# A change to a kernel

A Trainium2 kernel in raw Bass. Each change is traced through the code before it is run; then its result is given, and at the end why.

## The inputs

From the reference program:

~~~python
D_MODEL = 1024
BATCH = 1
SEQ = 512
DEPTH = 1
MEM_LEN = 256
CONV_W = 512
CONV_WIDTH = 3
ATT_HEADS = 8
ATT_DH = 64
ATT_W = ATT_HEADS * ATT_DH
MOBA_BLOCK = 256
MOBA_TOPK = 3
Q_CHUNK = 16
MEM_HEADS = 4
MEM_DH = 128
MEM_W = MEM_HEADS * MEM_DH
NUM_BUCKETS = 32
MAX_EXACT = NUM_BUCKETS // 2
MAX_DISTANCE = 1024
D_FF = 2816
FFN_CONV_WIDTH = 3
N_BRANCHES = 3
RMS_EPS = 1e-6
NEG = -1e30
IN_SPLITS = [CONV_W, CONV_W, CONV_W, ATT_W, ATT_W, ATT_W, MEM_W, D_MODEL, D_MODEL, D_MODEL]
IN_COLS = sum(IN_SPLITS)
IN_OFFSETS = list(np.cumsum(IN_SPLITS)[:-1])
HG_HEADS = 4
HG_DK = 128
HG_DV = 128
HG_WIDTH = HG_HEADS * HG_DV
SA_HEADS = 4
SA_DH = 64
SA_WIDTH = SA_HEADS * SA_DH
MEM_DH_2 = 64
MEM_WIDTH = MEM_HEADS * MEM_DH_2
MIX_WIDTH = HG_WIDTH + SA_WIDTH + MEM_WIDTH
IDX_HEADS = 8
IDX_DH = 64
TOPK_MAX = 256
N_MEM = 256
D_FF_2 = -(-8 * D_MODEL // (3 * 256)) * 256
CHUNK = 64
Q_BLOCK = 128
EPS = 1e-6
IN_WIDTH = sum(IN_SIZES)
f32 = jnp.float32
def setup_inputs(seed=0):
    out = dict(first_inputs(seed))
    for name, value in second_inputs(seed + 1).items():
        if name != "x":
            out[name + "_2"] = value
    return out
def setup_inputs(seed=0):
    import zlib
    import numpy as np
    out = dict(_drawn_inputs(seed))
    spreads = {}
    factors = {'g_mem': 7.573,
     'b_gate': 8.0,
     'ffn_conv_b': 5.857,
     'norm_mix_2': 6.531,
     'norm_mem_2': 41.967,
     'norm_ffn_2': 16.492,
     'hg_out_gain_2': 21.643,
     'sa_q_gain_2': 141.559,
     'sa_k_gain_2': 97.483,
     'mem_q_gain_2': 37.76,
     'mem_k_gain_2': 46.289}
    for name, (base, spread) in spreads.items():
        noise = np.random.default_rng([zlib.crc32(name.encode()), seed]).standard_normal(out[name].shape)
        drawn = base * np.exp(spread * noise) if base else spread * noise
        out[name] = __import__('jax').numpy.asarray(drawn.astype(out[name].dtype))
    for name, factor in factors.items():
        out[name] = (out[name] * factor).astype(out[name].dtype)
    return out
~~~

## The kernel

This version passes the check below. Parts that the changes do not touch are left out, as marked.

~~~python
import math
from contextlib import ExitStack
import numpy as np
import concourse.bass as bass
from concourse import mybir
F32 = mybir.dt.float32
F32R = mybir.dt.float32r
U8 = mybir.dt.uint8
ACT = mybir.ActivationFunctionType
ALU = mybir.AluOpType
AX = mybir.AxisListType
P = 128
D = 1024
KT = D // P
S = 512
TT = S // P
M = 256
MT = M // P
SLOT = 2048
COLS = SLOT // KT
DFF = 2816
FT = DFF // P
HEADS, DH = 8, 64
MHEADS, MDH = 4, 128
NB, NB_EXACT, NB_DIST = 32, 16, 1024
HG, HDK = 4, 128
SAH = 4
# ... lines 28 to 64 left out
PIECES = (0, 2, 4, KT)
# ... lines 66 to 72 left out
LOWS = [("mem", KT), ("x", KT), ("turn_mem", 4), ("turn_att", 4), ("conv", 4), ("merged", KT), ("mem_k2", KT),
        ("ffn", KT),
        ("mem_2", KT), ("x_2", KT), ("turn_mix", KT), ("ffn_2", KT)]
# ... lines 76 to 93 left out
class Slot:
    def __init__(self, bank, before, ready, load, per=0, ready_per=0):
        self.bank, self.before, self.ready, self.load = bank, before, ready, load
        self.per, self.ready_per = per, ready_per
def plan_banks():
    used, told = [0] * 8, [0] * 8
    slot = {}
    def use(key, bank, load=None):
        if load is None:
            told[bank] += 1
        slot[key] = Slot(bank, used[bank], told[bank] if load is None else load + 1, load)
        used[bank] += 1
    def tiles(name, n, banks=(0, 1, 2, 3), first=None, per=1):
        for t in range(n):
            last = first is not None and t % per == per - 1
            use((name, t), banks[t % len(banks)], first + t // per if last else None)
# ... lines 110 to 128 left out
    def attention(kind, n):
        for s in range(n):
            w = UNIT0[kind] + s
            use(("S", w), S_BANKS_2[s % 3] if kind == "mem_2" else S_BANKS[s % 4])
            use(("T", w), T_BANK)
            use(("O", w), O_BANK)
    tiles("mem_k", 4, first=0, per=2)
    tiles("mem_v", 4, (4, 5, 2, 3), first=2, per=2)
    use(("spread", "mem"), 6)
    tiles("qm", 4, first=FIRST["qm"], per=2)
    use(("spread", "x"), 6)
    tiles("bias", 2, (4, 5))
    attention("mem", MHEADS * TT)
    tiles("v", 8, (2, 3), first=FIRST["v"], per=4)
    tiles("turn_mem", 4)
    tiles("q", 4, first=FIRST["q"], per=2)
    tiles("k", 4, first=FIRST["k"], per=2)
    attention("att", HEADS * TT)
    tiles("cc", 4, (2, 3), first=FIRST["cc"], per=2)
    tiles("cv", 4, (2, 3), first=FIRST["cv"], per=2)
    tiles("cb", 4, (2, 3), first=FIRST["cb"], per=2)
# ... lines 150 to 152 left out
    tiles("w_out", KT, first=FIRST["w_out"], per=2)
# ... lines 154 to 157 left out
    tiles("up_second", 4, first=FIRST["up"] + 2, per=2)
# ... lines 159 to 161 left out
    tiles("mem_v2", 2, first=FIRST["mem_v2"], per=2)
# ... lines 163 to 170 left out
    tiles("hf", 4, first=FIRST["hf"], per=2)
    tiles("hq", 4, first=FIRST["hq"], per=2)
# ... lines 173 to 179 left out
    attention("mem_2", 2 * SAH * TT)
    tiles("hi", 8, (2, 3), first=FIRST["hi"], per=4)
    tiles("hg", 8, (2, 3), first=FIRST["hg"], per=4)
# ... lines 183 to 186 left out
    tiles("w_out_2", KT, (4, 5, 0, 1), first=FIRST["w_out_2"], per=2)
# ... lines 188 to 192 left out
class Chain:
    def __init__(self, engine, sem):
        self.engine, self.sem, self.n, self.add = engine, sem, 0, 0
# ... lines 196 to 199 left out
    def enter(self, i, per):
        self.start, self.per, self.add = self.n, per, i * per
    def leave(self, times):
        assert self.n - self.start == self.per, (self.n - self.start, self.per)
        self.n += self.per * (times - 1)
        self.add = 0
def build(nc, A, out):
    slot = plan_banks()
    ctx = ExitStack()
    with ctx:
        base = (nc.sbuf_base + 63) // 64 * 64
        K = 1024
        def at(name, offset, shape, dt=F32):
            return nc.alloc_sbuf_tensor_at(name, [P, *shape], dt, offset=base + offset)
# ... lines 214 to 216 left out
        raw = [at(f"raw{s}", (48 + 8 * s) * K, [SLOT]) for s in range(2)]
        w_hi = [at(f"w_hi{s}", (64 + 8 * s) * K, [SLOT], F32R) for s in range(2)]
        w_lo = [at(f"w_lo{s}", (80 + 8 * s) * K, [SLOT], F32R) for s in range(2)]
# ... lines 220 to 223 left out
        ssq_mem = at("ssq_mem", 102 * K, [M])
# ... lines 225 to 228 left out
        st = at("st", small + 3840, [6, 16])
        mx = at("mx", small + 4224, [8, 4])
        q_root = at("q_root", small + 1280, [2, 2, 16])
        AR = small + 4352
        rms = at("rms", AR + 96 * K, [S])
        for s, own_at in enumerate((40, 56, 44, 0)):
            w_hi.append(at(f"w_hi_own{s}", AR + own_at * K, [SLOT], F32R))
# ... lines 236 to 242 stand in the diff
        x_tok = at("x_tok", AR + 32 * K, [TT, D])
        qm = at("qm", AR + 48 * K, [4, S])
        mk = at("mk", AR + 56 * K, [4, M])
        mv = at("mv", AR + 60 * K, [MT, S])
        q = at("q", AR + 48 * K, [4, S])
        k = at("k", AR + 56 * K, [4, S])
        v = at("v", AR + 64 * K, [TT, S])
# ... lines 250 to 252 left out
        rms_mem = at("rms_mem", AR + 92 * K, [M])
# ... lines 254 to 269 left out
        mem2T = at("mem2T", 32 * K, [KT, M])
        mn2_hi = at("mn2_hi", 40 * K, [KT, M], F32R)
        mn2_lo = at("mn2_lo", AR + 88 * K, [KT, M], F32R)
        mix = at("mix", AR, [TT, D])
        g_tok = [at("g_tok0", AR + 64 * K, [TT, COLS]), at("g_tok1", AR + 26 * K, [TT, COLS])]
        abs_z = at("abs_z", AR + 16 * K, [HG * S])
        km_tok = at("km_tok", AR + 24 * K, [MT, M])
        km_sq = at("km_sq", AR + 40 * K, [MT, M])
        kmT = [at("kmT_even", AR + 26 * K, [2, M]), at("kmT_odd", AR + 24 * K, [2, M])]
        vm = at("vm", AR + 28 * K, [MT, M])
# ... lines 280 to 288 left out
        tok = [at(f"tok{c}", AR + (40 - 20 * c) * K, [TT, M]) for c in range(2)]
        tok_sq = at("tok_sq", AR + 44 * K, [TT, M])
# ... lines 291 to 295 left out
        sv = at("sv", AR + 68 * K, [TT, M])
# ... lines 297 to 303 left out
        th = [at(f"th{s}", AR + (24 + s) * K, [COLS]) for s in range(2)]
# ... lines 305 to 307 left out
        row_m = [at(f"row_m{s}", AR + (40 + s) * K, [M]) for s in range(NLP)]
        row_2 = [at(f"row_2{s}", AR + (72 + 2 * s) * K, [S]) for s in range(NLP)]
        pT_2 = [at(f"pT_2{s}", AR + (46 + 50 * s) * K, [TT, P]) for s in range(2)]
        assert base + AR + 98 * K <= nc.sbuf_usable_end, (base, AR, nc.sbuf_usable_end)
        bank = [ctx.enter_context(nc.psum_tensor(f"bank{b}", [P, 512], F32)) for b in range(8)]
        def sem(name):
            return ctx.enter_context(nc.semaphore(name))
        raw_full = [sem(f"raw_full{s}") for s in range(2)]
        hi_ready = sem("hi_ready")
        lo_ready = sem("lo_ready")
# ... lines 318 to 325 stand in the diff
        x_in = [sem("x_in0"), sem("x_in1")]
        vec_in, const_in, onehot_in = (sem(x_) for x_ in ("vec_in", "const_in", "onehot_in"))
        mem2_in, mask_in = sem("mem2_in"), sem("mask_in")
        set_up = sem("set_up")
        act_step, dve_step = sem("act_step"), sem("dve_step")
        squared = sem("squared")
        summed = sem("summed")
# ... lines 333 to 366 left out
        def turn(key, i=None):
            return slot[key].before if i is None else slot[key].before + slot[key].per * i
        def completion(key, i=None):
            s_ = slot[key]
            value = s_.ready if i is None else s_.ready + s_.ready_per * i
            return (bank_ready[s_.bank] if s_.load is None else w_used), value
# ... lines 373 to 375 left out
        def _(sp):
            def load(n):
                sp.dma_start(raw[n % 2][:, :], A["weights"][n, :, :]).then_inc(raw_full[n % 2], 16)
            def stream(first, last):
                if first % 2:
                    sp.wait_ge(lo_ready, first - 1)
                    load(first)
                    first += 1
                turns = (last - first) // 2
                with sp.Fori(0, turns) as i:
                    for c in range(2):
                        sp.wait_ge(lo_ready, first + c - 1 + 2 * i)
                        sp.dma_start(raw[c][:, :], A["weights"][bass.ds(first + c + 2 * i, 1), :, :]
                                     .rearrange("n p c -> p (n c)")).then_inc(raw_full[c], 16)
                if (last - first) % 2:
                    sp.wait_ge(lo_ready, last - 2)
                    load(last - 1)
            def toeplitz(pair):
                if pair >= 2:
                    sp.wait_ge(neg_max, UNIT0["att"] + 2 * TT * (pair - 1))
                src = A["bias_scratch"]
                for j in range(2):
# ... lines 398 to 424 stand in the diff
            x_half(1)
            sp.wait_ge(lo_ready, 3)
            load(4)
            sp.dma_start(x_tok[:, :, :], A["x_tok"].rearrange("(t p) d -> p t d", p=P)).then_inc(x_tok_in, 16)
            stream(5, FIRST["v"] + 2)
            sp.wait_ge(bank_free[slot["bias", 1].bank], turn(("bias", 1)) + 1)
            sp.dma_start(A["bias_scratch"], bias_row[0:HEADS, :]).then_inc(bias_saved, 16)
            sp.wait_ge(bias_saved, 16)
            toeplitz(0)
            toeplitz(1)
            stream(FIRST["v"] + 2, FIRST["cb"])
            toeplitz(2)
            stream(FIRST["cb"], FIRST["branch"])
# ... lines 438 to 447 stand in the diff
            sp.dma_start(causal[:, :], A["causal"]).then_inc(mask_in, 16)
            stream(FIRST["idx"] + 1, NLOADS)
            for j in range(KT):
                sp.wait_ge(bank_free[j % 4], turn(("down_2", j % 4), j // 4) + 1)
                sp.dma_start(out.rearrange("(k p) t -> k p t", p=P)[j, :, :], x[:, j, :]).then_inc(stored, 16)
            sp.wait_ge(stored, 16 * KT)
        @block.gpsimd
# ... lines 455 to 483 left out
        def _(act):
            link = Chain(act, act_step)
            n = {"sq": 0, "heads": 0, "x": 0}
            def ready(key, i=None):
                act.wait_ge(*completion(key, i))
            def frees(key, ins):
                ins.then_inc(bank_free[slot[key].bank], 1)
            def round_w(m, i=None, per=0):
                if i is None:
                    if m >= NLOADS:
                        return
                    act.wait_ge(raw_full[m % 2], 16 * (m // 2 + 1))
                    if PREVIOUS[m] is not None:
                        act.wait_ge(w_used, PREVIOUS[m] + 1)
                else:
                    act.wait_ge(raw_full[m % 2], 16 * (m // 2 + 1) + 8 * per * i)
                    act.wait_ge(w_used, m - 1 + per * i)
                nc.scalar.activation(w_hi[PLACE[m]][:, :], raw[m % 2][:, :], ACT.Copy).then_inc(hi_ready, 1)
            def squares(src):
                if n["sq"] >= 2:
                    act.wait_ge(summed, n["sq"] - 1)
                nc.scalar.activation(square[n["sq"] % 2][:, 0:src.shape[-1]], src, ACT.Square).then_inc(squared, 1)
                n["sq"] += 1
            def root(width, sem_in, value):
                act.wait_ge(sem_in, value)
                nc.scalar.activation(st[:, 1, 0:width], st[:, 0, 0:width], ACT.Sqrt).then_inc(root_ready, 1)
            def norm_root(name, tokens):
                root(tokens // P, bank_free[7], turn(("sum", name)) + 1)
            def raised(hi, src, gain, j):
                nc.scalar.activation(hi, src, ACT.Copy, scale=vcol(gain, j)).then_inc(rounded, 1)
            def keep_rms(name, dst, tokens=S):
                ready(("spread", name))
                frees(("spread", name), nc.scalar.activation(dst[:, 0:tokens], B(("spread", name))[:, 0:tokens],
                                                             ACT.Copy))
            def tokens_out(name, dst, first=0, count=TT):
                for t in range(first, first + count):
                    ready((name, t))
                    frees((name, t), nc.scalar.activation(dst(t), B((name, t))[:, 0:COLS], ACT.Copy,
                                                          scale=st[:, 5, t % TT:t % TT + 1]))
            def turned(name, tiles, dst, scale=1.0):
                for j in tiles:
                    ready((name, j))
                    nc.scalar.activation(dst(j), B((name, j))[:, :], ACT.Copy, scale=scale).then_inc(rounded, 1)
            def attention(kind, count, between=None):
                rb, tb = (row, pT) if kind in ("mem", "att") else (row_2, pT_2)
                for s in range(count + LAG):
                    if s >= LAG:
                        w = UNIT0[kind] + s - LAG
                        keys = UNITS[w][3]
                        ready(("T", w))
                        if w >= 2:
                            ready(("O", w - 2))
                        frees(("T", w), nc.scalar.activation(
                            tb[w % 2][:, 0:keys // P, :], B(("T", w))[:, 0:keys].rearrange("p (c t) -> p c t", t=P),
                            ACT.Copy))
                    if s < count:
# ... lines 540 to 543 left out
                        if kind == "mem_2":
                            rb = row_m if unit == "mem_2" else row_2
                        src = rb[w % NLP][:, 0:keys]
                        if unit in ("mem", "mem_2"):
                            src = B(("S", w))[:, 0:keys]
                            if w >= NLP:
                                ready(("T", w - NLP))
                        scale = MDH ** -0.5 if kind == "mem" else 1.0
                        if kind == "mem_2":
                            scale = q_root[:, int(unit == "mem_2"), 0, SAH * i + h:SAH * i + h + 1]
# ... lines 554 to 557 left out
            def head_squares(src, dst):
                nc.scalar.activation(dst, src, ACT.Square).then_inc(heads_sq, 1)
            def head_root(width):
                n["heads"] += 1
                root(width, heads_ms, n["heads"])
            def wait_own(key):
                act.wait_ge(bank_free[slot[key].bank], turn(key) + 1)
            act.wait_ge(set_up, 1)
# ... lines 566 to 589 stand in the diff
                raised(h_hi[:, j, :], x[:, j, :], "g_pre_mix", j)
                if j == 3:
                    round_w(3)
                if j == 4:
                    keep_rms("mem", rms_mem, M)
            round_w(4)
            act.wait_ge(x_tok_in, 16)
            token_squares(x_tok, TT, 10)
            act.wait_ge(rms_col, 1)
            for m in range(2):
                for t in (2 * m, 2 * m + 1):
                    ready(("mem_v", t))
                    frees(("mem_v", t), nc.scalar.activation(mv[:, t % 2, m * COLS:(m + 1) * COLS],
                                                             B(("mem_v", t))[:, 0:COLS], ACT.Copy,
                                                             scale=st[:, 5, 8 + t % 2:9 + t % 2]))
            root(TT, mean_ready, 2)
            round_w(FIRST["qm"] + 1)
            keep_rms("x", rms)
            round_w(FIRST["qm"] + 2)
            for t in range(2):
                ready(("bias", t))
                frees(("bias", t), nc.scalar.activation(bias_row[0:HEADS, t * 512:(t + 1) * 512],
                                                        B(("bias", t))[0:HEADS, :], ACT.Copy))
            def value_tiles(s):
                if s % 2 == 0 and 2 <= s <= 16:
                    tokens_out("v", lambda t: v[:, t % 4, t // 4 * COLS:(t // 4 + 1) * COLS], first=s // 2 - 1, count=1)
                if s == 8:
                    round_w(FIRST["q"])
            round_w(FIRST["v"] + 1)
            attention("mem", MHEADS * TT, value_tiles)
            act.wait_ge(bias_saved, 16)
            turned("turn_mem", range(4), lambda j: br_hi[:, 8 + j, :])
            for m in range(5):
                round_w(FIRST["q"] + m + 1)
            def conv_loads(s):
                if s in CONV_STEPS:
                    round_w(FIRST["cc"] + 2 + CONV_STEPS.index(s))
            attention("att", HEADS * TT, conv_loads)
            turned("turn_att", range(4), lambda j: br_hi[:, 4 + j, :])
            for t in range(4):
                wait_own(("cb", t))
                nc.scalar.activation(br_hi[:, t, :], cy[:, t, :], ACT.Copy).then_inc(rounded, 1)
            def merged_hi(j):
                act.wait_ge(merge_add, 4 + 16 + j + 1)
                nc.scalar.activation(br_hi[:, j, :], merged[:, j, :], ACT.Copy).then_inc(rounded, 1)
            def gates(i, last=False):
                for half in range(2):
                    for m in range(3):
                        round_w(FIRST["branch"] + 3 * half + m + 1, i, 6)
                        for t in range(2 * m, 2 * m + 2) if m < 2 else ():
                            c = 8 * half + t
                            act.wait_ge(bank_free[slot["branch", c].bank], turn(("branch", c), i) + 1)
                            nc.scalar.activation(gate[:, t, :], gate[:, t, :], ACT.Sigmoid,
                                                 bias=vec[:, bass.ds(8 * i + (VEC["b_gate"] + 4 * half + t), 1)]
                                                 ).then_inc(gated, 1)
                        if last and half and m == 1:
# ... lines 646 to 652 left out
            for m in range(4):
                round_w((FIRST["w_out"] + m + 1) if m < 3 else FIRST["up"] + 1)
                if m == 2:
                    round_w(FIRST["mem_k2"])
                for j in (2 * m, 2 * m + 1):
                    if j == 5:
                        round_w(FIRST["up"])
                    ready(("w_out", j))
                    squares(B(("w_out", j))[:, :])
                    frees(("w_out", j), nc.scalar.activation(mixed[:, j, :], B(("w_out", j))[:, :], ACT.Copy))
                    if m == 1:
                        act.wait_ge(mem2_in, 16)
                        for c in range(4 * (j % 2), 4 * (j % 2) + 4):
                            raised(mn2_hi[:, c, :], mem2T[:, c, :], "norm_mem_2", c)
            def next_input(gain, j):
                n["x"] += 1
                act.wait_ge(x_ready, n["x"])
                raised(h_hi[:, j, :], x[:, j, :], gain, j)
                squares(x[:, j, :])
            norm_root("mix", S)
            for j in range(KT):
                next_input("g_pre_ffn", j)
                if j == 4:
                    round_w(FIRST["up"] + 2)
            norm_root("ffn", S)
            round_w(FIRST["up"] + 3)
            keep_rms("ffn", rms)
            def up_turn(name, it, i=None):
                for m in range(2):
                    if i is not None:
                        round_w(FIRST["up"] + m + 6, i, 2)
                    elif it:
                        round_w(FIRST["up"] + m + 4)
# ... lines 686 to 699 left out
                for c in range(2):
                    act.wait_ge(prod, 2 * it + (c + 1))
                    nc.scalar.activation(a_hi[:, bass.ds(1024 * it + 512 * c, 512)], y[2 + c][:, :], ACT.Copy
# ... lines 703 to 707 left out
            act.wait_ge(mem2_in, 32)
            for g in range(4):
                for m in range(3):
                    if 3 * g + m + 2 <= 12:
                        round_w(FIRST["down"] + 3 * g + m + 2)
                    if m:
                        j = 2 * g + m - 1
                        raised(mn2_hi[:, j, :], mem2T[:, j, :], "norm_mem_2", j)
                        squares(mem2T[:, j, :])
                for c in range(2) if g == 3 else ():
                    round_w(FIRST["iq"] + c)
                for j in (2 * g, 2 * g + 1):
                    ready(("down", j % 4), j // 4)
                    squares(B(("down", j % 4))[:, :])
                    frees(("down", j % 4), nc.scalar.activation(down[:, j * S:(j + 1) * S], B(("down", j % 4))[:, :],
                                                                ACT.Copy))
            norm_root("down", S + M)
            round_w(FIRST["idx"])
            act.wait_ge(rms_col, 3)
            def memory_out(key, t, bank_cols, dst, last):
                ready(key)
                ins = nc.scalar.activation(dst[:, t, :], B(key)[:, bank_cols], ACT.Copy,
# ... lines 730 to 732 left out
            for t in range(MT):
                memory_out(("mem_k2", 0), t, slice(t * M, (t + 1) * M), km_tok, t == MT - 1)
            for j in range(2):
                next_input("norm_mix_2", j)
            for t in range(MT):
                memory_out(("mem_v2", t), t, slice(0, M), vm, True)
# ... lines 739 to 746 left out
            frees(("iwT", 0), nc.scalar.activation(iwT[0:IDXH, :], B(("iwT", 0))[0:IDXH, :], ACT.Copy))
            ready(("iw", 0))
            act.wait_ge(rms_col, 4)
            for t in range(TT):
                ins = nc.scalar.activation(iw[:, t, :], B(("iw", 0))[:, t * IDXH:(t + 1) * IDXH], ACT.Copy,
                                           scale=st[:, 5, 4 + t:5 + t])
            frees(("iw", 0), ins)
            round_w(FIRST["hf"])
            for odd in range(2):
                rows_ = slice(64 * odd, 64 * odd + 64)
                for f in range(2):
                    ready(("turn_km", f))
                    ins = nc.scalar.activation(kmT[odd][rows_, f, :], B(("turn_km", f))[rows_, 0:M], ACT.Copy,
# ... lines 760 to 798 left out
            for lv in range(LEVELS):
                half = 1 << lv
# ... lines 801 to 884 left out
            def up_2_turn(name, i=None):
# ... lines 886 to 891 left out
                if i is not None:
                    round_w(FIRST["up_2"] + 5, i, 2)
                else:
                    round_w(FIRST["up_2"] + 3)
                for c in range(2):
                    act.wait_ge(prod, FT + 2 * it + (c + 1))
                    nc.scalar.activation(a_hi[:, bass.ds(1024 * it + 512 * c, 512)], y[2 + c][:, :], ACT.Copy
# ... lines 899 to 902 left out
            for m in range(2, 12):
                round_w(FIRST["down_2"] + m)
        @block.vector
        def _(dve):
# ... lines 907 to 914 left out
            def split_w(m, i=None, per=0):
                if i is None and m >= NLOADS:
                    return
                dve.wait_ge(hi_ready, m + 1 if i is None else m + 1 + per * i)
                nc.vector.tensor_tensor(w_lo[PLACE[m]][:, :], raw[m % 2][:, :], w_hi[PLACE[m]][:, :].bitcast(F32),
                                        ALU.subtract).then_inc(lo_ready, 1)
            def split_part(m, part):
                if part == 0:
                    dve.wait_ge(hi_ready, m + 1)
                cut = slice(part * SLOT // 2, (part + 1) * SLOT // 2)
                ins = nc.vector.tensor_tensor(w_lo[PLACE[m]][:, cut], raw[m % 2][:, cut],
                                              w_hi[PLACE[m]][:, cut].bitcast(F32), ALU.subtract)
                if part == 1:
                    ins.then_inc(lo_ready, 1)
# ... lines 929 to 967 left out
            def low_part(lo, src, hi, key=None):
                n["low"] += 1
                dve.wait_ge(rounded, n["low"])
                nc.vector.tensor_tensor(lo, src, hi.bitcast(F32), ALU.subtract).then_inc(split, 1)
# ... lines 972 to 974 left out
            def low_gained(lo, src, gain, hi, j):
                n["low"] += 1
                dve.wait_ge(rounded, n["low"])
                nc.vector.scalar_tensor_tensor(out=lo, in0=src, scalar=vcol(gain, j), in1=hi.bitcast(F32),
                                               op0=ALU.mult, op1=ALU.subtract).then_inc(split, 1)
            def residual(name, src, gain, next_gain, tiles, between=None):
                spread = B(("spread", name))[:, :]
                ready(("spread", name))
                for j in tiles:
# ... lines 984 to 991 left out
                    if j > 1:
                        low_gained(h_lo[:, j - 1, :], x[:, j - 1, :], next_gain, h_hi[:, j - 1, :], j - 1)
                        add_squares(False)
                    if j == 0:
                        low_gained(h_lo[:, j, :], x[:, j, :], next_gain, h_hi[:, j, :], j)
# ... lines 997 to 999 left out
                if j == KT - 1:
                    low_gained(h_lo[:, j, :], x[:, j, :], next_gain, h_hi[:, j, :], j)
                    add_squares(False)
            def times_rms(name, loads, dst, scale=None):
                for m in range(loads):
                    split_w(FIRST[name] + m + 1)
# ... lines 1006 to 1016 left out
            def attention(kind, count, bias_of, dst, between=None):
                rb = row if kind in ("mem", "att") else row_2
                for s in range(count + LAG + 1):
                    if s < count:
# ... lines 1021 to 1025 left out
                        if kind == "mem_2":
                            scale = q_root[:, int(UNITS[w][0] == "mem_2"), 1, SAH * i + h:SAH * i + h + 1]
                        if UNITS[w][0] in ("mem", "mem_2"):
                            link(nc.vector.reduce_max(mx[:, w % 8, 0:1], S_, AX.X))
                            if kind == "mem":
                                scale = -MDH ** -0.5
                        else:
                            if w >= NLP:
                                ready(("T", w - NLP))
# ... lines 1035 to 1040 left out
                    if s >= LAG + 1:
# ... lines 1042 to 1046 left out
                        d = dst(h, i) if kind != "mem_2" else dst(h, i, UNITS[w][0])
# ... lines 1048 to 1054 left out
            def token_norm(tokens, first, keep):
                count = tokens // P
                dve.wait_ge(tok_sums, 1 + keep_of.index(keep))
                nc.vector.tensor_scalar(st[:, 0, 0:count], st[:, 4, first:first + count], 1.0 / D, EPS, ALU.mult, ALU.add
                                        ).then_inc(mean_ready, 1)
                dve.wait_ge(mean_ready, 1 + keep_of.index(keep))
                inverse_root(count)
                nc.vector.tensor_copy(st[:, 5, keep:keep + count], st[:, 2, 0:count]).then_inc(rms_col, 1)
# ... lines 1063 to 1083 stand in the diff
                    split_w(3)
                if j in (4, 6):
                    for t in (2, 3) if j == 4 else (0, 1):
                        dve.wait_ge(bank_free[6], turn(("spread", "mem")) + 1)
                        ready(("mem_k", t))
                        frees(("mem_k", t), nc.vector.tensor_tensor(mk[:, t, :], B(("mem_k", t))[:, 0:M],
                                                                    rms_mem[:, :], ALU.mult))
            split_w(4)
            token_norm(S, 10, 0)
            split_w(5)
            wait_free(("spread", "x"))
            for t in range(4):
                ready(("qm", t))
                normal("qm", t, qm[:, t, :])
                if t == 1:
                    split_w(6)
            split_w(FIRST["v"] + 1)
            attention("mem", MHEADS * TT, None, lambda h, i: o_tok[:, i, h * MDH:(h + 1) * MDH],
# ... lines 1102 to 1104 left out
            for m in range(2):
                split_w(FIRST["k"] + m + 1)
# ... lines 1107 to 1111 left out
            split_w(FIRST["cc"] + 1)
# ... lines 1113 to 1116 left out
            def conv_branch(s):
                for part_ in range(2):
                    if s - part_ in CONV_STEPS:
                        split_part(FIRST["cc"] + 2 + CONV_STEPS.index(s - part_), part_)
                if s - 1 in CONV_TILE[4:8]:
                    t = CONV_TILE.index(s - 1) - 4
# ... lines 1123 to 1129 left out
                part_, t = divmod(CONV_TILE.index(s), 4)
# ... lines 1131 to 1150 left out
            def merges(i, last=False):
                for half in range(2):
                    for m in range(3):
                        split_w(FIRST["branch"] + 3 * half + m + 1, i, 6)
                        for t in range(2 * m, 2 * m + 2) if m < 2 else ():
                            dve.wait_ge(merge_add, 1 + 4 * half + t + 8 * i)
                            ready(("branch", 8 * half + t), i)
                            normal("branch", 8 * half + t, gate[:, t, :])
                    for t in range(4):
                        c = 8 * half + 4 + t
                        dve.wait_ge(gated, 4 * half + t + 1 + 8 * i)
# ... lines 1162 to 1165 left out
                        dve.wait_ge(merge_add, 4 + 4 * half + t + 8 * i)
                        nc.vector.tensor_tensor(merged[:, 4 * half + t, :], merged[:, 4 * half + t, :],
                                                part[t % 2][:, :], ALU.add).then_inc(merge_add, 1)
                        if last and half:
# ... lines 1170 to 1176 left out
            for m in range(4):
                split_w((FIRST["w_out"] + m + 1) if m < 3 else FIRST["up"] + 1)
                if m == 2:
                    split_w(FIRST["mem_k2"])
                for j in (2 * m, 2 * m + 1):
                    if j == 5:
                        split_w(FIRST["up"])
                    add_squares(j == 0)
                    if m == 1:
                        for c in range(4 * (j % 2), 4 * (j % 2) + 4):
                            low_gained(mn2_lo[:, c, :], mem2T[:, c, :], "norm_mem_2", mn2_hi[:, c, :], c)
# ... lines 1188 to 1193 left out
            split_w(FIRST["up"] + 2)
            norm_scale("ffn", S)
            split_w(FIRST["up"] + 3)
# ... lines 1197 to 1199 left out
            def up_turn(name, it, i=None):
                for m in range(2):
                    if i is not None:
                        split_w(FIRST["up"] + m + 6, i, 2)
                    elif it:
                        split_w(FIRST["up"] + m + 4)
# ... lines 1206 to 1223 left out
                for c in range(2):
                    dve.wait_ge(a_up, 2 * it + (c + 1))
                    nc.vector.tensor_tensor(a_lo[:, bass.ds(1024 * it + 512 * c, 512)], y[2 + c][:, :],
                                            a_hi[:, bass.ds(1024 * it + 512 * c, 512)].bitcast(F32), ALU.subtract
# ... lines 1228 to 1235 left out
            for g in range(4):
                for m in range(3):
                    if 3 * g + m + 2 <= 12:
                        split_w(FIRST["down"] + 3 * g + m + 2)
                    if m:
                        j = 2 * g + m - 1
                        low_gained(mn2_lo[:, j, :], mem2T[:, j, :], "norm_mem_2", mn2_hi[:, j, :], j)
                        add_squares(j == 0, M, ssq_mem)
                for c in range(2) if g == 3 else ():
                    split_w(FIRST["iq"] + c)
                for j in (2 * g, 2 * g + 1):
                    add_squares(j == 0)
            norm_scale("down", S, extra=M)
# ... lines 1249 to 1253 left out
            split_w(FIRST["idx"])
# ... lines 1255 to 1315 left out
            for m in range(2):
                if m == 0:
# ... lines 1318 to 1321 left out
                    nc.vector.scalar_tensor_tensor(out=lf[:, :], in0=lf[:, :], scalar=0.0, in1=abs_z[:, :],
                                                   op0=ALU.min, op1=ALU.subtract).then_inc(log_used, 1)
# ... lines 1324 to 1350 left out
            for lv in range(LEVELS):
                half = 1 << lv
# ... lines 1353 to 1358 left out
                nc.vector.tensor_tensor(pairs(sfx)[:, :, 0, :], pairs(sfx)[:, :, 0, :],
                                        pairs(lf)[:, :, 1, half - 1:half].to_broadcast([P, blocks, half]),
                                        ALU.subtract).then_inc(suffix_ready, 1)
# ... lines 1362 to 1378 left out
            def value_gate_tail(s):
# ... lines 1380 to 1384 left out
                if s in (4, 6):
# ... lines 1386 to 1389 left out
                    cut = slice((s - 4) * S, (s - 2) * S)
# ... lines 1391 to 1496 left out
        def _(pe):
# ... lines 1498 to 1503 left out
            def weights(m, i=None, per=0):
                pe.wait_ge(lo_ready, m + 1 if i is None else m + 1 + per * i)
# ... lines 1506 to 1587 left out
            def attention(kind, count, qk, vv, between=None):
                rb, tb = (row, pT) if kind in ("mem", "att") else (row_2, pT_2)
                for s in range(count + LAG + 1):
# ... lines 1591 to 1608 left out
                            ins = nc.tensor.transpose(B(("T", u_))[:, c * P:(c + 1) * P],
                                                      rb[u_ % NLP][:, c * P:(c + 1) * P], ident[:, :])
                        done(("T", u_), ins)
                    if s >= LAG + 1:
# ... lines 1613 to 1615 left out
                        pe.wait_ge(bank_free[slot["T", u_].bank], turn(("T", u_)) + 1)
# ... lines 1617 to 1634 left out
            for kt in range(KT):
                if kt == PIECES[2]:
                    weights(0)
                elif kt in PIECES:
                    pe.wait_ge(lo_piece, PIECES.index(kt) + 1)
# ... lines 1640 to 1792 left out
            pe.wait_ge(split, LOW_END["mem_2"])
# ... lines 1794 to 1838 left out
            def level_products(first, last):
                for p_ in range(first, last):
# ... lines 1841 to 1856 left out
                    if kt == 0:
                        if t % 4 == 0:
                            weights(ld)
                        claim(key)
                    ins = product(B(key)[:, 0:COLS], h_hi[:, kt, ts], h_lo[:, kt, ts], w(ld, 1)[:, kt, :],
# ... lines 1862 to 1873 left out
            for lv in range(LEVELS):
                half = 1 << lv
                pe.wait_ge(z_ready, lv + 1)
                pe.wait_ge(low_ready, lv + 1)
                for h in range(HG):
# ... lines 1879 to 1881 left out
                    for c in range(TT):
                        z_ = chunk(z[lv % 2], h, c)
                        upper = z_.rearrange("p (n two l) -> p n two l", two=2, l=half)[:, :, 1, :]
                        at_ = (h % 2 * TT + c) * P // 2
                        ins = nc.tensor.matmul(B(key)[:, at_:at_ + P // 2].rearrange("p (n l) -> p n l", l=half), z_,
# ... lines 1887 to 1925 left out
            def value_gate_tail(s):
                for p_ in range(4 * s, 4 * s + 4) if s < 2 * SAH * TT else ():
                    t, kt = divmod(p_, KT)
                    ld, key, ts = FIRST["hi"] + t // TT, (("hi", "hg")[t // 8], t % 8), slice(t % TT * P, (t % TT + 1) * P)
                    if kt == 0:
                        weights(ld)
                        claim(key)
                    ins = product(B(key)[:, 0:COLS], h_hi[:, kt, ts], h_lo[:, kt, ts], w(ld, 1)[:, kt, :],
# ... lines 1934 to 1942 left out
            attention("mem_2", 2 * SAH * TT,
                      lambda unit, h, i, keys: ((pair(mqT, h, i * P, (i + 1) * P), pair(kmT[h % 2], h, 0, M))
                                                if unit == "mem_2" else
                                                (pair(sqT, h, i * P, (i + 1) * P), pair(skT[h % 2], h, 0, keys))),
                      lambda unit, h, c: (vm if unit == "mem_2" else sv)[:, c, h * 64:(h + 1) * 64],
                      value_gate_tail)
            def out_product(c, kt):
                ld, key, cs = FIRST["w_out_2"], ("w_out_2", c), slice(c * P, (c + 1) * P)
                if kt == 0:
                    weights(ld)
# ... lines 1953 to 1969 left out
            for m in range(1, 4):
                weights(FIRST["w_out_2"] + m)
# ... lines 1972 to 1982 left out
def bucket_onehot():
    dist = np.arange(1024) - (S - 1)
    n = np.maximum(dist, NB_EXACT).astype(np.float32)
    large = NB_EXACT + (np.log(n / np.float32(NB_EXACT)) / np.float32(math.log(NB_DIST / NB_EXACT))
                        * np.float32(NB - NB_EXACT)).astype(np.int32)
    bucket = np.where(dist < NB_EXACT, dist, np.minimum(large, NB - 1))
    bucket = np.where(dist < 0, NB, bucket)
    return (bucket[None, :] == np.arange(NB + 1)[:, None]).astype(np.float32)
def level_masks():
    s, t = np.arange(P)[:, None], np.arange(P)[None, :]
    out = np.zeros((P, LEVELS + 1, P), np.uint8)
# ... lines 1994 to 1997 left out
def packed(w, cols=COLS, ktiles=KT):
    return w.reshape(ktiles, P, -1, cols).transpose(2, 1, 0, 3).reshape(-1, P, ktiles * cols)
def mixed_rows(w):
    hg, sa, mem = w[:HG * HDK], w[HG * HDK:HG * HDK + SAH * 64], w[HG * HDK + SAH * 64:]
    return np.concatenate([mem, hg, sa], 0)
def lay_out_weights(a):
    w_in, w_in2 = a["w_in"][0], a["w_in_2"][0]
    o = np.cumsum([0, 512, 512, 512, 512, 512, 512, 512, 1024, 1024, 1024])
    cb, cc, cv, q, k, v, qm, ga, gb, gc = (packed(w_in[:, o[j]:o[j + 1]]) for j in range(10))
    branches = []
    for g, w in ((ga, a["w_conv_out"]), (gb, a["w_attn_out"]), (gc, a["w_mem_out"])):
        w = packed(w[0], 512, 4)
        branches += [g[0:2], w[0:1], g[2:4], w[1:2]]
    def up(w):
        a_, g_ = packed(w[:, :DFF]), packed(w[:, DFF:])
        return np.stack([a_, g_], 1).reshape(2 * DFF // COLS, P, SLOT)
    def down(w):
        w = np.pad(w, ((0, 3 * 8 * P - DFF), (0, 0))).reshape(3, 8, P, 4, COLS)
        return w.transpose(3, 0, 2, 1, 4).reshape(12, P, SLOT)
    o = np.cumsum([0, 512, 512, 512, 512, 256, 256, 256, 512, 64, 8, 256])
    hq, hf, hi, hg, sq, sk, sv, iq, ik, iw, mq = (w_in2[:, o[j]:o[j + 1]] for j in range(11))
    idx = packed(np.pad(np.concatenate([ik, ik, iw], 1), ((0, 0), (0, COLS - 136))))
    kv2 = packed(a["w_mem_kv_2"][0])
    parts = [packed(a["w_mem_kv"][0]), qm, v, q, k, cc, cv, cb, *branches, packed(a["w_out"][0]), kv2[0:1],
             up(a["w_up"][0]), down(a["w_down"][0]), kv2[1:2], packed(iq), idx, packed(hf),
             packed(hq), packed(sq), packed(sk), packed(mq), packed(sv), packed(hi), packed(hg),
             packed(mixed_rows(a["w_out_2"][0])), up(a["w_ffn_in_2"][0]), down(a["w_ffn_out_2"][0])]
    return np.ascontiguousarray(np.concatenate(parts, 0))
def columns(a):
    col = lambda x: x.reshape(-1, P).T
    names = ["g_pre_mix", "g_post_mix", "g_pre_ffn", "g_post_ffn", "g_mem", "norm_mix_2", "norm_mem_2",
             "norm_ffn_2", "b_gate", "conv_mix_w", "ffn_conv_w", "ffn_conv_b"]
    heads = [np.tile(a[x + "_2"].reshape(-1), 2)[:, None] for x in ("sa_q_gain", "mem_q_gain", "sa_k_gain",
# ... lines 2031 to 2047 stand in the diff
        "onehot": bucket_onehot(),
        "masks": level_masks(),
        "causal": np.where(np.arange(P)[None, :] <= np.arange(P)[:, None], 0, NEG).astype(np.float32),
    }
    nc = bacc.Bacc("TRN2", target_bir_lowering=False, num_devices=1)
    A = {name: nc.dram_tensor(name, value.shape, mybir.dt.from_np(value.dtype), kind="ExternalInput").ap()
         for name, value in arrays.items()}
    A["bias_scratch"] = nc.dram_tensor("bias_scratch", (HEADS, 1024), F32, kind="Internal").ap()
    out = nc.dram_tensor("outT", (D, S), F32, kind="ExternalOutput").ap()
    build(nc, A, out)
    r = run_bass_kernel_spmd(nc, [arrays], core_ids=[0])
    return np.ascontiguousarray(r.results[0]["outT"].T)[None]
~~~

## The check

Each version is built for the chip and then run in the instruction-level simulator with its race detector on. The run must end, and the outputs must be finite and agree with the reference within bounds. A version can fail by a data race, a semaphore race, a deadlock, NaN or inf, wrong values, a read of memory that it has not written, or a refusal by the build. The simulator fills memory that was never written with NaN and refuses most reads of bytes that still belong to an earlier tile. The race detector takes semaphore waits and drains, with what follows from them, as order. Queue order serves between TensorE's matmuls and transposes, except in the row-tile case below; on another engine it does not order a compute instruction's write after an earlier compute instruction's read, whatever the distance. It also counts as data races, when nothing orders them, two engines on one PSUM bank and 32-partition quadrant, reads included; two matmuls from different row tiles of one tiling mode into one bank and quadrant; and two Pool instructions in which different Q7 cores both read or both write the same 16 partitions, the cores being counted from each operand's start partition. A wait on an engine's compute instruction covers its earlier compute instructions. Most reads of SBUF or PSUM bytes last written under another tensor's name are refused, padding included.

## Change 1, to the kernel above

~~~diff
--- before.py
+++ after.py
@@ -236,7 +236,7 @@
             w_lo.append(at(f"w_lo_own{s}", AR + (own_at + 8) * K, [SLOT], F32R))
         br_hi = at("br_hi", AR, [3 * 4, S], F32R)
         br_lo = at("br_lo", AR + 24 * K, [3 * 4, S], F32R)
-        memT = at("memT", AR + 48 * K, [KT, M])
+        lead = at("lead", AR + 48 * K, [KT, 2, M])
         mn_hi = at("mn_hi", AR + 72 * K, [KT, M], F32R)
         mn_lo = at("mn_lo", AR + 80 * K, [KT, M], F32R)
         mem_tok = at("mem_tok", AR, [MT, D])
@@ -318,8 +318,7 @@
         w_used = sem("w_used")
         bank_ready = [sem(f"bank_ready{b}") for b in range(8)]
         bank_free = [sem(f"bank_free{b}") for b in range(8)]
-        mem_in = [sem(f"mem_in{c}") for c in range(3)]
-        raw_piece_in = [sem("raw_piece_in0"), sem("raw_piece_in1"), raw_full[0]]
+        lead_in = [sem("lead_in0"), sem("lead_in1"), raw_full[0]]
         hi_piece, lo_piece = sem("hi_piece"), sem("lo_piece")
         mem_tok_in, x_tok_in, tok_sums, mean_ready = (sem(x_) for x_ in ("mem_tok_in", "x_tok_in", "tok_sums",
                                                                          "mean_ready"))
@@ -398,27 +397,21 @@
                     sp.dma_start(toep[pair % 2][:, j, :],
                                  bass.AP(src.tensor, (2 * pair + j) * 1024, [[1, P], [1, 896]])
                                  ).then_inc(toep_in[pair % 2], 16)
-            def mem_piece(c):
+            def lead_piece(c):
                 piece = slice(PIECES[c], PIECES[c + 1])
-                sp.dma_start(memT[:, piece, :], A["memT"].rearrange("(k p) t -> p k t", p=P)[:, piece, :]
-                             ).then_inc(mem_in[c], 16)
-            def raw_piece(c):
-                piece = slice(PIECES[c] * COLS, PIECES[c + 1] * COLS)
-                sp.dma_start(raw[0][:, piece], A["weights"][0, :, piece]).then_inc(raw_piece_in[c], 16)
+                sp.dma_start(lead[:, piece, :, :], A["lead"][:, piece, :, :]).then_inc(lead_in[c], 16)
             def x_half(c):
                 half = slice(c * KT // 2, (c + 1) * KT // 2)
-                sp.dma_start(x[:, half, :], A["xT"].rearrange("(k p) t -> p k t", p=P)[:, half, :]).then_inc(x_in[c], 16)
+                sp.dma_start(x[:, half, :], A["xT"][:, half, :]).then_inc(x_in[c], 16)
             sp.dma_start(vec[:, :], A["vec"]).then_inc(vec_in, 16)
             for c in range(3):
-                mem_piece(c)
-                raw_piece(c)
+                lead_piece(c)
             load(1)
+            load(2)
             sp.dma_start(mem_tok[:, :, :], A["mem_tok"].rearrange("(t p) d -> p t d", p=P)).then_inc(mem_tok_in, 16)
             sp.dma_start(ident[:, :], A["ident"]).then_inc(const_in, 16)
             sp.dma_start(onehot[0:NB + 1, :], A["onehot"]).then_inc(onehot_in, 16)
             sp.dma_start(relb[0:NB, :], A["rel_bias"]).then_inc(onehot_in, 16)
-            sp.wait_ge(lo_ready, 1)
-            load(2)
             x_half(0)
             sp.wait_ge(lo_ready, 2)
             load(3)
@@ -438,10 +431,10 @@
             toeplitz(3)
             stream(FIRST["branch"], FIRST["w_out"] + 2)
             sp.wait_ge(w_used, FIRST["w_out"])
-            sp.dma_start(mem2T[:, :, :], A["mem2T"].rearrange("(k p) t -> p k t", p=P)).then_inc(mem2_in, 16)
+            sp.dma_start(mem2T[:, :, :], A["mem2T"][:, :, :]).then_inc(mem2_in, 16)
             stream(FIRST["w_out"] + 2, FIRST["down"] + 2)
             sp.wait_ge(w_used, FIRST["down"])
-            sp.dma_start(mem2T[:, :, :], A["mem2T"].rearrange("(k p) t -> p k t", p=P)).then_inc(mem2_in, 16)
+            sp.dma_start(mem2T[:, :, :], A["mem2T"][:, :, :]).then_inc(mem2_in, 16)
             stream(FIRST["down"] + 2, FIRST["idx"] + 1)
             sp.wait_ge(w_used, FIRST["mem_v2"])
             sp.dma_start(masks[:, :, :], A["masks"]).then_inc(mask_in, 16)
@@ -566,24 +559,22 @@
             nc.scalar.activation(st[:, 4, 15:16], ones[:, 0:1], ACT.Sqrt)
             act.wait_ge(vec_in, 16)
             for c in range(3):
-                act.wait_ge(mem_in[c], 16)
+                act.wait_ge(lead_in[c], 16)
+                piece = slice(PIECES[c], PIECES[c + 1])
+                nc.scalar.activation(w_hi[0][:, :].rearrange("p (k c) -> p k c", k=KT)[:, piece, :], lead[:, piece, 1, :],
+                                     ACT.Copy).then_inc(hi_ready if c == 2 else hi_piece, 1)
                 for j in range(PIECES[c], PIECES[c + 1]):
-                    raised(mn_hi[:, j, :], memT[:, j, :], "g_mem", j)
-                    if j == PIECES[c]:
-                        cut = slice(PIECES[c] * COLS, PIECES[c + 1] * COLS)
-                        act.wait_ge(raw_piece_in[c], 16)
-                        nc.scalar.activation(w_hi[0][:, cut], raw[0][:, cut], ACT.Copy
-                                             ).then_inc(hi_ready if c == 2 else hi_piece, 1)
+                    raised(mn_hi[:, j, :], lead[:, j, 0, :], "g_mem", j)
             def token_squares(src, count, first):
                 for t in range(count):
                     ins = nc.scalar.activation(src[:, t, :], src[:, t, :], ACT.Square,
                                                accum_out=st[:, 4, first + t:first + t + 1])
                 ins.then_inc(tok_sums, 1)
             round_w(1)
+            round_w(2)
             act.wait_ge(mem_tok_in, 16)
             token_squares(mem_tok, MT, 8)
             root(MT, mean_ready, 1)
-            round_w(2)
             for j in range(KT):
                 if j % 4 == 0:
                     act.wait_ge(x_in[j // 4], 16)
@@ -1063,21 +1054,21 @@
                 make_diag(count)
             keep_of = (8, 0)
             dve.wait_ge(vec_in, 16)
-            for j in range(KT):
-                low_gained(mn_lo[:, j, :], memT[:, j, :], "g_mem", mn_hi[:, j, :], j)
-                if j in PIECES:
-                    c = PIECES.index(j)
-                    cut = slice(PIECES[c] * COLS, PIECES[c + 1] * COLS)
-                    if c == 2:
-                        dve.wait_ge(hi_ready, 1)
-                    else:
-                        dve.wait_ge(hi_piece, c + 1)
-                    nc.vector.tensor_tensor(w_lo[0][:, cut], raw[0][:, cut], w_hi[0][:, cut].bitcast(F32), ALU.subtract
-                                            ).then_inc(lo_ready if c == 2 else lo_piece, 1)
+            for c in range(3):
+                piece = slice(PIECES[c], PIECES[c + 1])
+                if c == 2:
+                    dve.wait_ge(hi_ready, 1)
+                else:
+                    dve.wait_ge(hi_piece, c + 1)
+                tiled = lambda a: a[0][:, :].rearrange("p (k c) -> p k c", k=KT)[:, piece, :]
+                nc.vector.tensor_tensor(tiled(w_lo), lead[:, piece, 1, :], tiled(w_hi).bitcast(F32), ALU.subtract
+                                        ).then_inc(lo_ready if c == 2 else lo_piece, 1)
+                for j in range(PIECES[c], PIECES[c + 1]):
+                    low_gained(mn_lo[:, j, :], lead[:, j, 0, :], "g_mem", mn_hi[:, j, :], j)
             split_w(1)
+            split_w(2)
             dve.wait_ge(const_in, 16)
             token_norm(M, 8, 8)
-            split_w(2)
             for j in range(KT):
                 low_gained(h_lo[:, j, :], x[:, j, :], "g_pre_mix", h_hi[:, j, :], j)
                 if j == 3:
@@ -2031,17 +2022,20 @@
                                                                     "mem_k_gain")]
     heads.append(col(a["hg_out_gain_2"]))
     return np.ascontiguousarray(np.concatenate([col(a[x]) for x in names] + heads, 1))
+def partition_rows(a):
+    return np.ascontiguousarray(a.T.reshape(KT, P, -1).transpose(1, 0, 2))
 def kernel(**inputs):
     import concourse.bacc as bacc
     from concourse.bass_utils import run_bass_kernel_spmd
     a = {name: np.asarray(value) for name, value in inputs.items()}
+    weights = lay_out_weights(a)
     arrays = {
-        "weights": lay_out_weights(a),
-        "xT": np.ascontiguousarray(a["x"][0].T),
-        "memT": np.ascontiguousarray(a["mem"][0].T),
+        "weights": weights,
+        "xT": partition_rows(a["x"][0]),
+        "lead": np.stack([partition_rows(a["mem"][0]), weights[0].reshape(P, KT, COLS)], 2),
         "mem_tok": a["mem"][0],
         "x_tok": a["x"][0],
-        "mem2T": np.ascontiguousarray(a["mem_2"][0].T),
+        "mem2T": partition_rows(a["mem_2"][0]),
         "vec": columns(a),
         "rel_bias": a["rel_bias"],
         "ident": np.eye(P, dtype=np.float32),
~~~

### Trace

1. The hunks in order.
 - Allocation: `memT` [KT, M] at AR+48K becomes `lead` [KT, 2, M] at AR+48K.
 - Semaphores: `mem_in` and `raw_piece_in` give way to `lead_in = [lead_in0, lead_in1, raw_full[0]]`.
 - SP queue: `mem_piece` and `raw_piece` become `lead_piece`. `x_half` reads a reshaped `xT`. `load(2)` moves up behind `load(1)`, and `sp.wait_ge(lo_ready, 1)` is deleted.
 - SP queue, later: the two `mem2T` loads read a reshaped source.
 - ACT queue: the three pieces read `lead`; `round_w(2)` moves before `token_squares(mem_tok, ...)`.
 - DVE queue: the piece loop is regrouped; `split_w(2)` moves before `token_norm(M, 8, 8)`.
 - Host: `partition_rows` and the array "lead" are added.

2. Space of `lead`. Its row is 8·2·256·4 = 16384 bytes, so it covers AR+48K to AR+64K; `memT` covered 48K to 56K. The new bytes, 56K to 64K, are those of `mk` (56K to 60K) and `mv` (60K to 64K), and of `w_hi_own1`. Can an `mk` write land before `lead` tiles 4 to 7 have been read? DVE writes `mk` after `ready(("mem_k", t))`, which is `w_used` from PE. That product needs the eight mn_lo tiles, and each `low_gained` that reads `lead` ends in `.then_inc(split, 1)`. ACT's reads of `lead` signal `rounded`, `hi_piece` and `hi_ready`, which DVE waits on. PE's per-tile `split` waits stand in omitted lines, so that one link is not visible. `mv` is written by ACT after `ready(("mem_v", t))`, which lies behind the same products. Some tensor addresses (around lines 250 to 269) are omitted too; no printed tensor live this early collides.

3. Host layout. `partition_rows` takes [tokens, 1024], transposes, reshapes to [8, 128, tokens] and moves partitions first: [128, 8, tokens]. This is the order that `(k p) t -> p k t` gave. `weights[0]` is [128, 2048], reshaped to [128, 8, 256]; the stack on axis 2 makes [128, 8, 2, 256]. Index 0 is the memory and index 1 the weight, as `lead[:, j, 0, :]` and `lead[:, piece, 1, :]` read them. `xT` and `mem2T` match their tiles [P, KT, tokens]. The values are right.

4. Operands. For c = 0, piece 0:2, `w_hi[0]` viewed "p (k c) -> p k c" and sliced is [128, 2, 256]; `lead[:, 0:2, 1, :]` is [128, 2, 256] with step 512 floats between tiles. For c = 2 both are [128, 4, 256]. Partitions stay in dim 0, all operands are in SBUF, and the same cut goes to `tiled(w_lo)`. The shapes are legal. `piece` is evaluated at once by the lambda, inside its own trip.

5. Counter order. ACT issues for c = 0 the weight rounding, then raised 0, 1; c = 1 tiles 2, 3; c = 2 tiles 4 to 7. DVE waits `hi_piece` 1, `hi_piece` 2, `hi_ready` 1, and its `n["low"]` runs 1 to 8 in tile order. Each wait meets the producer with its own number. `lo_ready` takes its first increment from c = 2, then `split_w(1)` gives 2 and `split_w(2)` gives 3. SP's later waits at 2 and 3 before loads 3 and 4 still match.

6. Deadlock through the moved `round_w(2)`? If it has a predecessor, it waits `w_used >= PREVIOUS[2] + 1`; at most loads 0 or 1 precede it. Those uses need pieces and low parts that DVE issues before `split_w(2)`, and `split_w(1)` is ahead of it as well. Nothing printed needs `token_squares` first, so no cycle appears.

7. Removed wait. The deleted `sp.wait_ge(lo_ready, 1)` guarded two things. First, overwriting `raw[0]`: load 0 no longer passes through `raw[0]`, so load 2 is its first writer and no earlier reader exists. That hazard is gone. Second, it kept load 2 from starting before the third leading piece had been consumed. Is the second use still needed?

8. The semaphore `raw_full[0]`. `lead_piece(2)` does `.then_inc(lead_in[2], 16)`, and `lead_in[2]` is `raw_full[0]`. `load(2)` does `.then_inc(raw_full[2 % 2], 16)`, again `raw_full[0]`. Between their issues on SP stands only `load(1)`, on `raw_full[1]`, and no wait. So both DMAs can be in flight on one semaphore. ACT's trip c = 2 executes `act.wait_ge(lead_in[2], 16)`, that is `raw_full[0] >= 16`.

9. Can load 2 help to meet that wait? The Trainium skill's DMA page states that a DMA's 16 counts come from up to 16 engines finishing independently, that issue on the same queue does not make completion FIFO, and that two DMAs in flight sharing one semaphore let a wait for the first pass before it has fully landed. For example, 10 counts from `lead` piece 2 and 6 from load 2 sum to 16. The strongly ordered semaphore write does order one engine's increment after that engine's earlier data, but it says nothing about an engine that has not yet got there. So the wait can be met by different increments, and ACT may read `lead[:, 4:8, 1, :]` while part of it is unwritten.

10. Does another line close it? Before that read ACT waits `vec_in`, `lead_in[0]` and `lead_in[1]`, which belong to other DMAs. Load 2 has no condition on ACT or DVE. Formerly `lo_ready` 1 came only from DVE's c = 2 subtraction, which lay after ACT's wait, so load 2 could not count early. Nothing replaces that chain. The later `round_w(2)` waits for 32, the total of both, and is sound.

11. Neighbours on the same pattern. `load(3)` shares `raw_full[1]` with `load(1)` but sits behind `lo_ready` 2, after load 1 was rounded and split. `load(4)` sits behind `lo_ready` 3, after load 2 was split. `lead_in0`, `lead_in1`, `x_in` and `mem_tok_in` serve one DMA each. The fault is confined to `raw_full[0]` at 16.

12. Weighing. The layout, shapes, counts and the reuse by `mk` hold on the printed lines. The unordered pair of increments on `raw_full[0]` against a wait at 16 is present on every schedule as issued. The possible early read of `lead` tiles 4 to 7 is only its consequence. The forecast is a semaphore race at ACT's third leading-piece wait.

Verdict before the run: it fails with a semaphore race (chance of passing: 6 in 100).

### Result

The version failed with a semaphore race.

~~~text
SemaphoreRace: Activation (I-449) waits for semaphore $100 raw_full0 >= 16, which can be met by SP (I-186) (incremented it to 16) and also by SP (I-188) (incremented it to 32): on hardware the wait may pass after either.
~~~

## Trying a fix

Steps 8 to 10 already found this: Activation's wait `raw_full0 >= 16` can be met by SP I-186, the third `lead_piece`, or with I-188, `load(2)`. A repair must order I-188 after I-186's 16 counts; an SP wait on them does so and leaves every later total alone.

~~~diff
--- before.py
+++ after.py
@@ -408,4 +408,5 @@
                 lead_piece(c)
             load(1)
+            sp.wait_ge(raw_full[0], 16)
             load(2)
             sp.dma_start(mem_tok[:, :, :], A["mem_tok"].rearrange("(t p) d -> p t d", p=P)).then_inc(mem_tok_in, 16)
~~~

Before `load(2)` is issued, only `lead_piece(2)` can raise `raw_full[0]`, so SP's wait for 16 means its full completion. The second increment is then ordered after those that ACT's wait counts. `round_w(2)` still finds 32. The leading pieces depend on no compute engine, so no cycle arises, and `load(2)` still does not wait for `lo_ready` 1. What remains is a hidden fault, perhaps in left-out PE waits or in the space of `lead`. Chance of passing: 88 in 100.

The patched version passed the check.

The run confirms that the wait cures the race in the simulator; no chip ran the patched version. "A repair must order I-188 after I-186's 16 counts" is false: a semaphore of its own for the third lead piece, with the even loads' totals lowered, would also do. The wait adds more order than needed: load 2 no longer overlaps that piece, and `mem_tok` and the DMAs queued behind it are held too.

## Why change 1 failed

Two DMAs that can be in flight together may not share a semaphore on which a wait counts only the first, by the Trainium skill's DMA page. Before the change the kernel shared it too, through `raw_piece_in`, but `lo_ready` 1 came from DVE's third subtraction, behind ACT's wait. A chip would be harmed by the skill's account: early engine counts of load 2 can fill the 16 while part of `lead[:, 4:8, :, :]` is stale.

The trace in hindsight. The forecast was right. Steps 8 to 10 decided it.

Step 2 is false at "`ready(("mem_k", t))`, which is `w_used` from PE". With `per=2`, `plan_banks` gives a load only to t = 1 and 3; t = 0 and 2 wait on `bank_ready`. DVE's first `mk` write is t = 2, so it waits on `bank_ready`. The step's list of tensors on 56K to 64K also leaves out `k` (56K to 64K) and `w_lo_own2` (52K to 60K).

Step 2 also rests on omitted PE waits, and step 6 on the unprinted `PREVIOUS`. The patched version keeps the layout, the reuse by `mk` and the moved `round_w(2)`, and it passed, so in the simulator those doubts are settled for it.

To carry over. When a DMA is issued earlier by deleting a wait, list every DMA that increments its semaphore, and check that each lower wait on that semaphore was passed, or its counts had all arrived, before the moved DMA can count.
